# Expert weight streaming: new DRAM packing, new ring placement after the first pass, and paired gate/up loads

A Trainium2 kernel in raw Bass, reviewed for correctness before it was run.

## The reference

~~~python
import math
import jax, jax.numpy as jnp
from jax import lax
import numpy as np
D_MODEL = 1024
BATCH = 1
SEQ = 512
DEPTH = 2
MIX_W = 768
XATT_HEADS = 4
XATT_DH = 64
XATT_W = XATT_HEADS * XATT_DH
MEM_LEN = 256
CONV_K = 3
ML_HEADS = 6
ML_DH = MIX_W // ML_HEADS
CHUNK = 128
D_IN_CONV = 3 * MIX_W + XATT_W
D_IN_MLSTM = 4 * MIX_W + 2 * ML_HEADS + XATT_W
N_CONV = (DEPTH + 1) // 2
N_MLSTM = DEPTH // 2
N_EXPERTS = 32
N_GROUPS = 8
EXPERTS_PER_GROUP = N_EXPERTS // N_GROUPS
TOP_K = 2
D_FF = 512
MOE_BLOCK = 128
ALPHA = (2.0 * DEPTH) ** 0.25
BETA = (8.0 * DEPTH) ** -0.25
LN_EPS = 1e-5
kernel_name = "hybrid_conv_mlstm_xattn_moe_deepnorm"
def layer_norm(x, g, b):
    xf = x.astype(jnp.float32)
    mu = jnp.mean(xf, axis=-1, keepdims=True)
    var = jnp.mean(jnp.square(xf - mu), axis=-1, keepdims=True)
    return ((xf - mu) * lax.rsqrt(var + LN_EPS) * g + b).astype(x.dtype)
def conv_mixer(x, w_in, conv_w):
    proj = x @ w_in
    bg = proj[..., :MIX_W]
    cg = proj[..., MIX_W:2 * MIX_W]
    xin = proj[..., 2 * MIX_W:3 * MIX_W]
    q_mem = proj[..., 3 * MIX_W:]
    u = cg * xin
    seq = u.shape[1]
    up = jnp.pad(u, ((0, 0), (CONV_K - 1, 0), (0, 0)))
    c = (conv_w[0] * up[:, 0:seq] + conv_w[1] * up[:, 1:seq + 1] + conv_w[2] * up[:, 2:seq + 2])
    return bg * c, q_mem
def mlstm_cell(q, k, v, log_i, log_f):
    nb, nh, seq, dh = q.shape
    nc = seq // CHUNK
    q = q.reshape(nb, nh, nc, CHUNK, dh)
    k = k.reshape(nb, nh, nc, CHUNK, dh)
    v = v.reshape(nb, nh, nc, CHUNK, dh)
    log_i = log_i.reshape(nb, nh, nc, CHUNK)
    log_f = log_f.reshape(nb, nh, nc, CHUNK)
    b = jnp.cumsum(log_f, axis=-1)
    g = b[..., -1]
    a = g[..., None] - b + log_i
    def step(carry, inp):
        c_st, n_st, m_st = carry
        kc, vc, ac, gc = inp
        m_new = jnp.maximum(gc + m_st, ac.max(-1))
        decay = jnp.exp(gc + m_st - m_new)
        w = jnp.exp(ac - m_new[..., None])
        c_new = decay[..., None, None] * c_st + jnp.einsum('bhl,bhld,bhle->bhde', w, kc, vc)
        n_new = decay[..., None] * n_st + jnp.einsum('bhl,bhld->bhd', w, kc)
        return (c_new, n_new, m_new), (c_st, n_st, m_st)
    init = (jnp.zeros((nb, nh, dh, dh), jnp.float32),
            jnp.zeros((nb, nh, dh), jnp.float32),
            jnp.zeros((nb, nh), jnp.float32))
    xs = (jnp.moveaxis(k, 2, 0), jnp.moveaxis(v, 2, 0), jnp.moveaxis(a, 2, 0), jnp.moveaxis(g, 2, 0))
    _, (c_prev, n_prev, m_prev) = lax.scan(step, init, xs)
    c_prev = jnp.moveaxis(c_prev, 0, 2)
    n_prev = jnp.moveaxis(n_prev, 0, 2)
    m_prev = jnp.moveaxis(m_prev, 0, 2)
    causal = jnp.tril(jnp.ones((CHUNK, CHUNK), dtype=bool))
    d = jnp.where(causal, b[..., :, None] - b[..., None, :] + log_i[..., None, :], -jnp.inf)
    inter = b + m_prev[..., None]
    m_t = jnp.maximum(d.max(-1), inter)
    s = jnp.einsum('bhcld,bhcsd->bhcls', q, k) * jnp.exp(d - m_t[..., None])
    w_inter = jnp.exp(inter - m_t)
    num = (jnp.einsum('bhcls,bhcsd->bhcld', s, v)
           + w_inter[..., None] * jnp.einsum('bhcld,bhcde->bhcle', q, c_prev))
    den = s.sum(-1) + w_inter * jnp.einsum('bhcld,bhcd->bhcl', q, n_prev)
    h = num / jnp.maximum(jnp.abs(den), jnp.exp(-m_t))[..., None]
    return h.reshape(nb, nh, seq, dh)
def mlstm_mixer(x, w_in, gate_b, norm_g):
    nb, seq, _ = x.shape
    proj = x @ w_in
    o0 = 4 * MIX_W
    def heads(t):
        return t.reshape(nb, seq, ML_HEADS, ML_DH).transpose(0, 2, 1, 3).astype(jnp.float32)
    q = heads(proj[..., 0:MIX_W])
    k = heads(proj[..., MIX_W:2 * MIX_W]) * (ML_DH ** -0.5)
    v = heads(proj[..., 2 * MIX_W:3 * MIX_W])
    o_gate = proj[..., 3 * MIX_W:4 * MIX_W]
    log_i = (proj[..., o0:o0 + ML_HEADS] + gate_b[:ML_HEADS]).astype(jnp.float32).transpose(0, 2, 1)
    log_f = jax.nn.log_sigmoid((proj[..., o0 + ML_HEADS:o0 + 2 * ML_HEADS]
                                + gate_b[ML_HEADS:]).astype(jnp.float32)).transpose(0, 2, 1)
    q_mem = proj[..., o0 + 2 * ML_HEADS:]
    h = mlstm_cell(q, k, v, log_i, log_f)
    mu = jnp.mean(h, axis=-1, keepdims=True)
    var = jnp.mean(jnp.square(h - mu), axis=-1, keepdims=True)
    h = ((h - mu) * lax.rsqrt(var + LN_EPS)).transpose(0, 2, 1, 3).reshape(nb, seq, MIX_W)
    h = (h * norm_g).astype(x.dtype)
    return jax.nn.sigmoid(o_gate) * h, q_mem
def cross_attention(q_mem, mem, w_kv):
    nb, seq, _ = q_mem.shape
    kv = mem @ w_kv
    k = kv[..., :XATT_W].reshape(nb, -1, XATT_HEADS, XATT_DH)
    v = kv[..., XATT_W:].reshape(nb, -1, XATT_HEADS, XATT_DH)
    q = q_mem.reshape(nb, seq, XATT_HEADS, XATT_DH)
    s = jnp.einsum('bshd,bmhd->bhsm', q, k).astype(jnp.float32) * (XATT_DH ** -0.5)
    p = jax.nn.softmax(s, axis=-1).astype(v.dtype)
    return jnp.einsum('bhsm,bmhd->bshd', p, v).reshape(nb, seq, XATT_W)
def grouped_moe(x2, router_w, router_b, w_gate, w_up, w_down):
    n_tok, d = x2.shape
    scores = jax.nn.sigmoid((x2 @ router_w).astype(jnp.float32))
    sel = (scores + router_b).reshape(n_tok, N_GROUPS, EXPERTS_PER_GROUP)
    group_score = lax.top_k(sel, TOP_K)[0].sum(-1)
    _, g_idx = lax.top_k(group_score, 1)
    in_group = jnp.take_along_axis(sel, g_idx[:, :, None], axis=1)[:, 0]
    _, local = lax.top_k(in_group, TOP_K)
    expert = g_idx * EXPERTS_PER_GROUP + local
    gates = jnp.take_along_axis(scores, expert, axis=1)
    gates = gates / gates.sum(-1, keepdims=True)
    n_asg = n_tok * TOP_K
    e_flat = expert.reshape(n_asg)
    tok_flat = jnp.repeat(jnp.arange(n_tok, dtype=jnp.int32), TOP_K)
    g_flat = gates.reshape(n_asg)
    counts = jax.ops.segment_sum(jnp.ones((n_asg,), jnp.int32), e_flat, num_segments=N_EXPERTS)
    padded = (counts + MOE_BLOCK - 1) // MOE_BLOCK * MOE_BLOCK
    pad_end = jnp.cumsum(padded)
    pad_start = pad_end - padded
    start = jnp.cumsum(counts) - counts
    order = jnp.argsort(e_flat)
    e_sorted = e_flat[order]
    dest = pad_start[e_sorted] + (jnp.arange(n_asg, dtype=jnp.int32) - start[e_sorted])
    n_rows = ((n_asg + MOE_BLOCK - 1) // MOE_BLOCK + N_EXPERTS) * MOE_BLOCK
    n_blocks = n_rows // MOE_BLOCK
    tok_buf = jnp.zeros((n_rows,), jnp.int32).at[dest].set(tok_flat[order])
    gate_buf = jnp.zeros((n_rows,), x2.dtype).at[dest].set(g_flat[order].astype(x2.dtype))
    block_start = jnp.arange(n_blocks, dtype=jnp.int32) * MOE_BLOCK
    block_expert = jnp.clip(jnp.searchsorted(pad_end, block_start, side='right'), 0, N_EXPERTS - 1)
    xb = x2[tok_buf].reshape(n_blocks, MOE_BLOCK, d)
    def expert_block(args):
        xblk, e = args
        h = jax.nn.silu(xblk @ w_gate[e]) * (xblk @ w_up[e])
        return h @ w_down[e]
    yb = lax.map(expert_block, (xb, block_expert)).reshape(n_rows, d)
    return jnp.zeros_like(x2).at[tok_buf].add(yb * gate_buf[:, None])
def setup_inputs(seed: int = 0) -> dict:
    key = jax.random.key(seed)
    ks = jax.random.split(key, 20)
    f32 = jnp.float32
    nrm = lambda k, s, sc: jax.random.normal(k, s, f32) * sc
    gate_i = nrm(ks[5], (N_MLSTM, ML_HEADS), 0.1)
    gate_f = jax.random.uniform(ks[6], (N_MLSTM, ML_HEADS), f32, 3.0, 6.0)
    return {
        "x": nrm(ks[0], (BATCH, SEQ, D_MODEL), 1.0),
        "mem": nrm(ks[1], (BATCH, MEM_LEN, D_MODEL), 1.0),
        "conv_w_in": nrm(ks[2], (N_CONV, D_MODEL, D_IN_CONV), D_MODEL ** -0.5),
        "conv_w": nrm(ks[3], (N_CONV, CONV_K, MIX_W), CONV_K ** -0.5),
        "mlstm_w_in": nrm(ks[4], (N_MLSTM, D_MODEL, D_IN_MLSTM), D_MODEL ** -0.5),
        "mlstm_gate_b": jnp.concatenate([gate_i, gate_f], axis=-1),
        "mlstm_norm_g": 1.0 + nrm(ks[7], (N_MLSTM, MIX_W), 0.02),
        "w_kv_mem": nrm(ks[8], (DEPTH, D_MODEL, 2 * XATT_W), D_MODEL ** -0.5),
        "w_out": nrm(ks[9], (DEPTH, MIX_W + XATT_W, D_MODEL), (MIX_W + XATT_W) ** -0.5 * BETA),
        "ln1_g": 1.0 + nrm(ks[10], (DEPTH, D_MODEL), 0.02),
        "ln1_b": nrm(ks[11], (DEPTH, D_MODEL), 0.02),
        "ln2_g": 1.0 + nrm(ks[12], (DEPTH, D_MODEL), 0.02),
        "ln2_b": nrm(ks[13], (DEPTH, D_MODEL), 0.02),
        "router_w": nrm(ks[14], (D_MODEL, N_EXPERTS), D_MODEL ** -0.5),
        "router_b": nrm(ks[15], (N_EXPERTS,), 0.01),
        "w_gate": nrm(ks[16], (DEPTH, N_EXPERTS, D_MODEL, D_FF), D_MODEL ** -0.5),
        "w_up": nrm(ks[17], (DEPTH, N_EXPERTS, D_MODEL, D_FF), D_MODEL ** -0.5),
        "w_down": nrm(ks[18], (DEPTH, N_EXPERTS, D_FF, D_MODEL), D_FF ** -0.5 * BETA),
    }
def reference(x, mem, conv_w_in, conv_w, mlstm_w_in, mlstm_gate_b, mlstm_norm_g, w_kv_mem, w_out,
              ln1_g, ln1_b, ln2_g, ln2_b, router_w, router_b, w_gate, w_up, w_down):
    nb, seq, d = x.shape
    for i in range(DEPTH):
        j = i // 2
        if i % 2 == 0:
            h_loc, q_mem = conv_mixer(x, conv_w_in[j], conv_w[j])
        else:
            h_loc, q_mem = mlstm_mixer(x, mlstm_w_in[j], mlstm_gate_b[j], mlstm_norm_g[j])
        h_mem = cross_attention(q_mem, mem, w_kv_mem[i])
        y = jnp.concatenate([h_loc, h_mem], axis=-1) @ w_out[i]
        x = layer_norm(ALPHA * x + y, ln1_g[i], ln1_b[i])
        m = grouped_moe(x.reshape(nb * seq, d), router_w, router_b,
                        w_gate[i], w_up[i], w_down[i]).reshape(nb, seq, d)
        x = layer_norm(ALPHA * x + m, ln2_g[i], ln2_b[i])
    return x
_drawn_inputs = setup_inputs
def setup_inputs(seed=0):
    import zlib
    import numpy as np
    out = dict(_drawn_inputs(seed))
    spreads = {}
    factors = {'mlstm_norm_g': 3.743}
    for name, (base, spread) in spreads.items():
        noise = np.random.default_rng([zlib.crc32(name.encode()), seed]).standard_normal(out[name].shape)
        drawn = base * np.exp(spread * noise) if base else spread * noise
        out[name] = __import__('jax').numpy.asarray(drawn.astype(out[name].dtype))
    for name, factor in factors.items():
        out[name] = (out[name] * factor).astype(out[name].dtype)
    return out
~~~

## The kernel before

This version passed the check below.

Parts that the change does not touch are left out, as marked.

~~~python
import concourse.bass as bass
from concourse import mybir
from contextlib import ExitStack
F32 = mybir.dt.float32
F32R = mybir.dt.float32r
BF16 = mybir.dt.bfloat16
I32 = mybir.dt.int32
U32 = mybir.dt.uint32
ALU = mybir.AluOpType
ACT = mybir.ActivationFunctionType
AX = mybir.AxisListType
P = 128
D_MODEL = 1024
SEQ = 512
DEPTH = 2
MIX_W = 768
XATT_HEADS = 4
XATT_DH = 64
XATT_W = XATT_HEADS * XATT_DH
MEM_LEN = 256
ML_HEADS = 6
ML_DH = MIX_W // ML_HEADS
CHUNK = 128
N_CHUNKS = SEQ // CHUNK
N_EXPERTS = 32
N_GROUPS = 8
PER_GROUP = N_EXPERTS // N_GROUPS
D_FF = 512
ALPHA = (2.0 * DEPTH) ** 0.25
LN_EPS = 1e-5
TT = SEQ // P
KT = D_MODEL // P
MT = MEM_LEN // P
BLK = 64
RING = 3
W_UNIT = 4096
W_EXP = 3 * W_UNIT
UNITS = 3 * RING + 1
STREAM = [("gu", 0, 0), ("gu", 0, 1)]
for _e in range(1, N_EXPERTS):
    STREAM += [("gu", _e, 0), ("gu", _e, 1), ("dn", _e - 1, 0)]
STREAM += [("dn", N_EXPERTS - 1, 0)]
SLOTS = 128
BIG = 1e30
SMALLS = 352
GATE_ROWS = 96 + ML_HEADS
PLACE = (0, 1, 2, 5, 4, 6, 8, 7, 3, 9)
EARLY = (0, 0)
HALVED = 2
class Chain:
    def __init__(self, sem):
        self.sem, self.n = sem, 0
    def bind(self, eng):
        self.eng = eng
    def then(self, ins):
        ins.then_inc(self.sem, 1)
        self.n += 1
        self.eng.wait_ge(self.sem, self.n)
def build_trunk(nc, x, xT_in, memT_in, conv_slabs, conv_qm, mlstm_w_in, smalls, w_kv_mem, w_out,
                ln1_g, ln1_b, ln2_g, ln2_b, w_pack, out):
    ctx = ExitStack()
    with ctx:
        phase_sems = []
        def sb(name, shape, dt=F32, at=ctx):
            return at.enter_context(nc.sbuf_tensor(name, shape, dt))
        def sem(name, at=ctx):
            if at is ctx:
                return ctx.enter_context(nc.semaphore(name))
            handle = nc.alloc_semaphore(name=name)
            phase_sems.append(handle)
            return handle
        def end_phase():
            nc.clear_and_free_semaphores(list(phase_sems))
            phase_sems.clear()
            nc.all_engine_barrier()
        ring_at = -(-nc.sbuf_base // 32) * 32
        ring = sb("ring", [P, RING * W_EXP])
        x_sb = sb("x_sb", [P, TT, D_MODEL])
        xT_at = -(-nc.sbuf_base // 32) * 32
        xT = sb("xT", [P, KT, SEQ])
        ident = sb("ident", [P, P])
        future_big = sb("future_big", [P, P])
        before = sb("before", [P, P], BF16)
        ones_bf = sb("ones_bf", [P, P], BF16)
        ones_f = sb("ones_f", [P, P])
        ahead = sb("ahead", [P, PER_GROUP, PER_GROUP])
        zero_bf = sb("zero_bf", [P, 1], BF16)
        row_of_block = sb("row_of_block", [P, BLK])
        down_from_32 = sb("down_from_32", [P, N_EXPERTS])
        row1_of_slot = sb("row1_of_slot", [P, SLOTS])
        row1_of_block = sb("row1_of_block", [P, BLK])
        tok_code = sb("tok_code", [P, TT, 2], BF16)
        half_of_row = sb("half_of_row", [P, 1])
        stats, mv = sb("stats", [P, TT, 2, 6]), sb("mv", [P, TT, 4])
        eps_col = sb("eps_col", [P, 1])
        smalls_sb = sb("smalls_sb", [P, SMALLS])
        router_sb = smalls_sb[:, 0:256].rearrange("p (k e) -> p k e", k=KT)
        router_bias = smalls_sb[:, 256:288]
        conv_taps = smalls_sb[:, 288:306].rearrange("p (j f) -> p j f", j=3)
        norm_g_sb = smalls_sb[:, 306:312]
        gate_bias = smalls_sb[0:32 + ML_HEADS, 312:313]
        ln1_cols = smalls_sb[:, 320:352].rearrange("p (m l k) -> p m l k", m=2, l=DEPTH)
        kv_sb = sb("kv_sb", [P, 2, 512])
        kmT, vm = (kv_sb[:, i, :].rearrange("p (j m) -> p j m", j=2) for i in range(2))
# ... lines 105 to 111 left out
        bank = [ctx.enter_context(nc.psum_tensor(f"bank{i}", [P, 512], F32)) for i in range(8)]
        R0, R1, R2 = (ring[:, i * W_EXP:(i + 1) * W_EXP] for i in range(RING))
        w_out_sb = R2[:, 0:8192]
        headsT = R2[:, 8192:12288].rearrange("p (k s) -> p k s", k=KT)
        x1_dram = [nc.dram_tensor(f"x1_rows_{l}", [2 * SEQ, D_MODEL // 2], F32, kind="Internal").ap()
                   for l in range(DEPTH)]
        x2_dram = nc.dram_tensor("x2_rows", [SEQ, D_MODEL], F32, kind="Internal").ap()
        top_dram = nc.dram_tensor("top_rows", [N_CHUNKS, ML_HEADS * P], F32, kind="Internal").ap()
        dve_chain, act_chain, pool_chain = (Chain(sem(n)) for n in ("dve_chain", "act_chain", "pool_chain"))
        const_ready = sem("const_ready")
        in_x, in_mem, in_small = sem("in_x"), sem("in_mem"), sem("in_small")
        in_xT = [sem(f"in_xT{i}") for i in range(4)]
        in_w_out = [sem(f"in_w_out{l}") for l in range(DEPTH)]
        in_w_out1 = sem("in_w_out1_first")
        in_slab, in_w = ([sem(f"{n}{i}") for i in range(2)] for n in ("in_slab", "in_w"))
        in_first = [sem(f"in_first{i}") for i in range(4)]
        in_kv, in_qm = [sem(f"in_kv{l}") for l in range(DEPTH)], sem("in_qm")
        in_mem2 = sem("in_mem2")
        in_kv_half = [in_kv[1], sem("in_kv1_values")]
        in_unit = [None] * DEPTH
        def place_of(kind, e, h=0):
            n = STREAM.index((kind, e, h))
            return PLACE[n % UNITS], n // UNITS
        def unit(i):
            if i == 3 * RING:
                return xT[:, :, :].rearrange("p k s -> p (k s)")
            return ring[:, i * W_UNIT:(i + 1) * W_UNIT]
        def gate_up_view(i):
            return unit(i).rearrange("p (c f x) -> p c f x", c=4, f=2)
        def down_view(i):
            return unit(i).rearrange("p (f c d) -> p f c d", f=2, c=2)
        def load_unit(eng, l, n):
            kind, e, h = STREAM[n]
            at = PLACE[n % UNITS]
            eng.dma_start(unit(at), w_pack[l, e, 2 if kind == "dn" else h]).then_inc(in_unit[l][at], 16)
        def load_half(eng, l, n, a):
            kind, e, h = STREAM[n]
            at, z = PLACE[n % UNITS], slice(W_UNIT // 2 * a, W_UNIT // 2 * (a + 1))
            eng.dma_start(unit(at)[:, z], w_pack[l, e, 2 if kind == "dn" else h][:, z]).then_inc(in_unit[l][at], 16)
        def unit_landed(eng, l, kind, e, h=0):
            i, use = place_of(kind, e, h)
            by_halves = use and i in PLACE[:HALVED]
            eng.wait_ge(in_unit[l][i], 16 * (use + (2 if by_halves else 1)))
        def halves_at(name, shape, hi_at, lo_at):
            return [nc.alloc_sbuf_tensor_at(f"{name}_{part}", shape, F32R, offset=at)
                    for part, at in (("hi", hi_at), ("lo", lo_at))]
        class Attention:
            def __init__(self, tag, at, qmT, kT, v, probs, probsT, vec):
                self.qmT, self.kT, self.v, self.probs, self.probsT = qmT, kT, v, probs, probsT
                self.top, self.total, self.inv = vec
                self.scored, self.maxed, self.exped, self.normed, self.turned, self.copied, self.valued, self.out = (
                    sem(f"att_{n}_{tag}", at) for n in ("scored", "maxed", "exped", "normed", "turned", "copied",
                                                        "valued", "out"))
                self.banks = ((bank[6], bank[7]), (bank[0], bank[1]))
            def scores(self, j, t):
                return self.banks[j][t // 2][:, (t % 2) * 256:(t % 2) * 256 + 256]
            def pe(self, pe, step, p):
                rows = [slice(64 * j, 64 * j + 64) for j in range(2)]
                if step == "S":
                    if p:
                        pe.wait_ge(self.copied, 4 * p)
                    for t in range(TT):
                        for j in range(2):
                            last = nc.tensor.matmul(self.scores(j, t), self.qmT[rows[j], p, t * P:(t + 1) * P],
# ... lines 176 to 195 left out
            def dve(self, dve, step, p):
                if step == "S":
# ... lines 198 to 200 left out
                    for j in range(2):
                        for b in range(2):
                            last = nc.vector.tensor_reduce(self.top[:, 4 * j + 2 * b:4 * j + 2 * b + 2],
                                                           self.banks[j][b][:, :].rearrange("p (t m) -> p t m", t=2),
                                                           AX.X, ALU.max)
                    dve_chain.then(last)
                    nc.vector.tensor_scalar(self.top[:, 8:16], self.top[:, 0:8], -XATT_DH ** -0.5, None,
# ... lines 208 to 236 left out
        def std_of_tile(act, t, var_ready, std_ready):
            act.wait_ge(var_ready, t + 1)
            nc.scalar.activation(mv[:, t, 3:4], mv[:, t, 1:2], ACT.Sqrt, bias=eps_col[:, :]).then_inc(std_ready, 1)
        x2_half = halves_at("x2_half", [P, KT, SEQ], xT_at, ring_at + 4 * 2 * W_EXP)
        w1_half = [halves_at(f"w1_half{i}", [P, KT * P], ring_at + 4 * o, ring_at + 4 * o + 4096)
                   for i, o in enumerate((8192, 10240, 2 * W_EXP + 4096, 2 * W_EXP + 6144))]
        W1_EARLY = 2
# ... lines 244 to 247 left out
        def conv_blocks(ph, pad, onehot, ln_rows):
# ... lines 249 to 280 left out
            UB = 3
# ... lines 282 to 303 left out
            def first_weights(eng, b):
                eng.wait_ge(in_first[b], 16)
                return slab[0][:, 0, 4 * b:4 * b + 4, :]
            def place_free(eng, i):
                if i >= 3:
                    eng.wait_ge(projected, units.index(pieces[i - 3]) + 1)
            def evacuated(eng, n):
                upto = units[:n + 1]
# ... lines 312 to 351 left out
            def conv_sp(sp):
# ... lines 353 to 371 left out
                sp.dma_start(wqm, conv_qm.rearrange("p (k n) -> p k n", k=KT)).then_inc(in_qm, 16)
                sp.dma_start(x_sb[:, :, :], x[0].rearrange("(t p) d -> p t d", p=P)).then_inc(in_x, 16)
                load_slab(2)
                sp.wait_ge(projected, units.index(("vm", 0, 1)) + 1)
                sp.dma_start(w_out_sb, w_out[0]).then_inc(in_w_out[0], 16)
                for f in range(3, MIX_W // P):
# ... lines 378 to 521 left out
            def products_done(eng):
                eng.wait_ge(projected, len(units))
            def all_read(eng):
                evacuated(eng, len(units) - 1)
# ... lines 526 to 560 left out
        def out_blocks(l, ph, mem_l, pad, ln_rows, conv, xgT0, ln2_rows, xturned, xcopied, stored, indexed):
# ... lines 562 to 580 left out
            CODE_BANK, FIRST_BANK, T_BANK, GW_BANK = bank[1], bank[2:4], bank[6:8], bank[6]
            CODES, PICKED, POS_AT = 2 + PER_GROUP, N_EXPERTS + N_GROUPS, 256
# ... lines 583 to 588 left out
            def out_sp(sp):
                if conv:
                    conv["taps_done"](sp)
                for row, dst in ((ln1_g, ln_g), (ln1_b, ln_b)):
                    sp.dma_start(dst[:, :], row[l].unsqueeze(0).broadcast_to([P, D_MODEL])).then_inc(in_ln, 16)
                if conv:
                    conv["products_done"](sp)
# ... lines 596 to 601 left out
                for t in range(TT - 1):
# ... lines 603 to 606 left out
                    sp.dma_start(x1_dram[l].rearrange("(t p h) d -> p t (h d)", t=TT, h=2)[:, t, :],
                                 x_sb[:, t, :]).then_inc(stored, 16)
                sp.wait_ge(b_done, TT)
                for n in (8, 9):
                    load_unit(sp, l, n)
                sp.wait_ge(normed, TT)
            def out_pe(pe):
                first_ks = range(KT if conv else 6)
                def project(o, n, t, k, first=False):
                    (w_hi, w_lo), (h_hi, h_lo) = ((a[:, k, :] for a in w_half[n]), (a[:, k, t * P:(t + 1) * P] for a in h_half))
                    for i, (a, b) in enumerate(((h_hi, w_hi), (h_lo, w_hi), (h_hi, w_lo))):
# ... lines 618 to 658 left out
                def route(t, b):
# ... lines 660 to 667 left out
                    if b:
                        last.then_inc(routed, 1)
                def count(t):
                    pe.wait_ge(chosen, t + 1)
                    for q in range(t + 1):
# ... lines 673 to 766 left out
            def out_act(act):
# ... lines 768 to 807 left out
                act.dma_start(x1_dram[l].rearrange("(t p h) d -> p t (h d)", t=TT, h=2)[:, TT - 1, :],
                              x_sb[:, TT - 1, :]).then_inc(stored, 16)
            def out_dve(dve):
                then = dve_chain.then
                V = nc.vector
                def residual(o, t, n, done):
                    half = x_sb[:, t, n * 512:(n + 1) * 512]
                    V.scalar_tensor_tensor(half, half, ALPHA, o[:, :], ALU.mult, ALU.add).then_inc(done, 1)
                def finish_sum(t):
                    xt, m = x_sb[:, t, :], mv[:, t, :]
# ... lines 818 to 840 left out
                def choose(t):
# ... lines 842 to 858 left out
                    V.scalar_tensor_tensor(in_groups(taken[:, t, 0:N_EXPERTS]), in_groups(rank[:, :]), 1.5,
                                           gsum[:, :].unsqueeze(2).broadcast_to([P, N_GROUPS, PER_GROUP]),
                                           ALU.is_lt, ALU.mult).then_inc(chosen, 1)
                def place(t):
                    dve.wait_ge(counted, t + 1)
                    dve.wait_ge(chosen, t + 1)
# ... lines 865 to 918 left out
                then(V.tensor_reduce(slot_pos[:, :, :], codes[:, :, :, 2:CODES].rearrange("p g t c -> p g c t"), AX.X, ALU.add))
                V.tensor_reduce(most[:, 0:1], totals[:, 0:N_EXPERTS], AX.X, ALU.max)
                then(V.tensor_reduce(most[:, 1:2], totals[:, N_EXPERTS:PICKED], AX.X, ALU.max))
                then(V.scalar_tensor_tensor(most[:, 2:3], most[:, 1:2], float(BLK - SLOTS), most[:, 0:1], ALU.add, ALU.max))
                then(V.tensor_copy(most_rows[0:1, 0:1], most[0:1, 2:3]))
            return out_sp, out_pe, code_rows, out_act, out_dve
# ... lines 925 to 937 left out
        def expert_phase(l, mem_l):
            ph = ExitStack()
            ph.callback(end_phase)
            last_layer = l == DEPTH - 1
            with ph:
                s = lambda n: sem(f"{n}_{l}", ph)
                xg = [x_sb[:, i, :] for i in range(3)]
                spent = mem_l["onehot"][:, :, :, :].rearrange("p t g r -> p (t g r)").bitcast(F32)
                xgT = [a.rearrange("p (k r) -> p k r", k=KT) for a in (kv_sb[:, :, :].rearrange("p i x -> p (i x)"), spent[:, 0:1024])]
                gateT = [x_sb[:, 3, 256 * i:256 * (i + 1)].rearrange("p (j r) -> p j r", j=2) for i in range(2)]
                pick = [x_sb[:, 3, 512 + 256 * i:768 + 256 * i].rearrange("p (j r) -> p j r", j=PER_GROUP) for i in range(2)]
                pad = sb(f"pad_{l}", [P, 2560], at=ph)
                ln_rows = sb(f"ln1_rows_{l}", [P, 2 * D_MODEL], at=ph)
                ln_g, ln_b = ln_rows[:, 0:D_MODEL], ln_rows[:, D_MODEL:2 * D_MODEL]
                if l == 0:
                    conv_sp, conv_pool, conv_pe, conv_act, conv_dve, conv = conv_blocks(ph, pad, mem_l["onehot"][:, :, :, :], ln_rows)
# ... lines 954 to 969 left out
                half_read = s("p2_half_read")
                in_unit[l] = [s(f"in_unit_{i}") for i in range(UNITS)]
                back = [s(f"p3_back{t}") for t in range(TT)]
                ln_spread, ln_copied = s("p2_ln_spread"), s("p2_ln_copied")
# ... lines 974 to 976 left out
                X_BANK, H_BANK, GU_BANK, Y_BANK, ACC = bank[0], bank[1], bank[2:4], bank[4:6], bank[6:8]
                LN_BANK = (bank[7], bank[5])
                onehot, parts = mem_l["onehot"], mem_l["gate_parts"]
                x1_rows = x1_dram[l].rearrange("(s h) d -> s (h d)", h=2)
                to_rows = out[0] if last_layer else x2_dram
                LAST = N_EXPERTS - 1
                wkv = R2[:, 4096:8192].rearrange("p (h k n) -> p h k n", h=2, k=KT)
                memT = spent.rearrange("p (k m) -> p k m", k=KT)
                by_tile = lambda a, t, b: a[:, 4 * b:4 * b + 4, t * P:(t + 1) * P]
                turn_bank = lambda t, b: bank[(0, 6, 2, 4)[t] + b]
                in_bank = lambda t, b: turn_bank(t, b)[:, :].rearrange("p (k s) -> p k s", k=4)
                later_sp, later_pool, later_pe, later_act, later_dve = later_blocks(
                    l, ph, x1_rows, to_rows, ln_g, ln_b, scattered, acc_read)
                out_sp, out_pe, code_rows, out_act, out_dve = out_blocks(
                    l, ph, mem_l, pad, ln_rows, conv, xgT[0], (ln_g, ln_b), xturned, xcopied, stored, indexed)
                with nc.Block() as block:
                    @block.sync
                    def _(sp):
                        def unit_free(n):
                            kind, e, h = STREAM[n]
                            if kind == "gu":
                                sp.wait_ge(gu_done, 2 * e + h + 1)
                            else:
                                sp.wait_ge(y_done, e + 1)
                        def vacated(place):
                            unit_free(max(n for n in range(len(STREAM)) if PLACE[n % UNITS] == place))
                        if l == 0:
                            conv_sp(sp)
                        out_sp(sp)
                        for row, dst in ((ln2_g, ln_g), (ln2_b, ln_b)):
                            sp.dma_start(dst[0:1, :], row[l].unsqueeze(0)).then_inc(in_ln, 16)
                        for n in range(UNITS, UNITS + HALVED):
                            sp.wait_ge(half_read, n - UNITS + 1)
                            load_half(sp, l, n, 0)
                            unit_free(n - UNITS)
                            load_half(sp, l, n, 1)
                        for n in range(UNITS + HALVED, len(STREAM) - 2):
                            unit_free(n - UNITS)
                            load_unit(sp, l, n)
                        for i, e in enumerate((LAST - 1, LAST)):
                            at, _ = place_of("dn", e)
                            unit_free(len(STREAM) - 2 + i - UNITS)
                            for f, done in ((0, in_unit[l][at]), (1, last_dn[i])):
                                sp.dma_start(down_view(at)[:, f], w_pack[l, e, 2].rearrange("p (f c d) -> p f c d", f=2, c=2)[:, f]
                                             ).then_inc(done, 16)
                        if not last_layer:
                            vacated(7)
                            sp.dma_start(wkv[:, 0], w_kv_mem[1].rearrange("p (h k n) -> p h k n", h=2, k=KT)[:, 0]
                                         ).then_inc(in_kv_half[0], 16)
                            sp.wait_ge(gu_done, 2 * N_EXPERTS)
                            sp.dma_start(memT, memT_in.rearrange("p (k m) -> p k m", k=KT)).then_inc(in_mem2, 16)
                            sp.dma_start(wkv[:, 1], w_kv_mem[1].rearrange("p (h k n) -> p h k n", h=2, k=KT)[:, 1]
                                         ).then_inc(in_kv_half[1], 16)
                            vacated(0)
                            load_mlstm_slab(sp, 0)
                        later_sp(sp)
                        for i in range(3):
                            sp.wait_ge(scattered[i], 16 * len(range(i, N_GROUPS, 3)))
                        if not last_layer:
                            for t in range(TT):
                                sp.dma_start(x_sb[:, t, :], x2_dram[t * P:(t + 1) * P, :]).then_inc(back[t], 16)
                            vacated(1)
                            load_mlstm_slab(sp, 1)
                    @block.gpsimd
                    def _(pool):
                        def gather(g):
                            if g >= 3:
                                pool.wait_ge(scattered[g % 3], 16 * (g // 3))
                            nc.gpsimd.indirect_dma_start(xg[g % 3], None, x1_rows,
                                                         bass.IndirectOffsetOnAxis(ap=tok_of_slot[:, g:g + 1], axis=0),
                                                         bounds_check=SEQ - 1, oob_is_err=False
                                                         ).then_inc(gathered[g % 3], 16)
# ... lines 1049 to 1055 left out
                        for g in range(N_GROUPS):
                            pool.wait_ge(normed, g + 1)
                            nc.gpsimd.indirect_dma_start(to_rows,
                                                         bass.IndirectOffsetOnAxis(ap=tok_of_slot[:, g:g + 1], axis=0),
                                                         xg[g % 3], None, bounds_check=SEQ - 1, oob_is_err=False
                                                         ).then_inc(scattered[g % 3], 16)
# ... lines 1062 to 1065 left out
                    def _(pe):
# ... lines 1067 to 1079 left out
                        def gate_up(e, halves=(0, 1)):
                            if e >= 2:
                                pe.wait_ge(hid_done, e - 1)
                            for h in halves:
                                pe.wait_ge(xcopied, h + 1 if e == 0 else 2 * (e // 2) + 2)
                                unit_landed(pe, l, "gu", e, h)
                                gu = gate_up_view(place_of("gu", e, h)[0])
                                for c in range(4):
                                    for f in range(2):
                                        last = nc.tensor.matmul(GU_BANK[e % 2][64 * f:64 * f + 64, :],
                                                                xgT[e // 2 % 2][:, 4 * h + c, 64 * (e % 2):64 * (e % 2) + 64],
                                                                gu[:, c, f, :], start=(h == 0 and c == 0), stop=(h == 1 and c == 3))
                                    if c == 1 and 2 * e + h < HALVED:
                                        last.then_inc(half_read, 1)
                                last.then_inc(gu_done, 1)
# ... lines 1095 to 1285 left out
                    def _(dve):
                        dve_chain.bind(dve)
                        then = dve_chain.then
                        V = nc.vector
# ... lines 1290 to 1373 left out
                        later_dve(dve)
                        if not last_layer:
                            for j in range(3):
                                V.memset(by_k(w1_half[0][0])[:, :, 32 * j + ML_HEADS:32 * j + 32].bitcast(F32), 0.0)
# ... lines 1378 to 1389 left out
        def later_blocks(l, ph, x1_rows, to_rows, ln_g, ln_b, scattered, acc_read):
# ... lines 1391 to 1418 left out
                            if begin:
                                begin(b)
                            with eng.Fori(0, N_EXPERTS) as e:
                                step(e, b * N_EXPERTS + e, b)
                            eng.nop()
                        with eng.Else():
                            eng.nop()
                    if after:
                        after()
                    eng.nop()
                with eng.Else():
                    eng.nop()
            def later_sp(sp):
                def before():
                    for i in range(3):
                        sp.wait_ge(scattered[i], 16 * len(range(i, N_GROUPS, 3)))
                    for t in range(TT):
                        sp.dma_start(x_sb[:, t, :], x1_rows[t * P:(t + 1) * P, :]).then_inc(again, 16)
                def step(e, n, b):
                    sp.wait_ge(y_done, n + 1)
                    for h, done in ((0, in_gu1), (1, in_gu1), (2, in_dn1)):
                        sp.dma_start(unit(3 + h), w_pack[l, bass.ds(e, 1), h].rearrange("o p x -> p (o x)")).then_inc(done, 16)
                def after():
                    for t in range(TT):
                        sp.wait_ge(normed, t + 1)
                        sp.dma_start(to_rows[t * P:(t + 1) * P, :], x_sb[:, t, :]).then_inc(put, 16)
                    sp.wait_ge(put, 16 * TT)
                turns(sp, step, before=before, after=after)
            def later_pool(pool):
                def step(e, n, b):
                    pool.wait_ge(xturned, n + 1)
                    pool.wait_ge(code_read, n + 1)
                    nc.gpsimd.tensor_tensor(rows_idx, idx, no_rows, ALU.add).then_inc(indexed, 1)
                    pool.drain()
                    nc.gpsimd.indirect_dma_start(xg, None, x1_dram[l],
                                                 bass.IndirectOffsetOnAxis(ap=rows_idx, axis=0)).then_inc(gathered, 16)
                turns(pool, step)
            def later_pe(pe):
                def before():
                    pe.wait_ge(acc_read, N_GROUPS)
                    for free in (y_done, xturned, combined):
                        pe.sem_inc(free, 1)
                def step(e, n, b):
# ... lines 1462 to 1478 left out
                    pe.wait_ge(in_gu1, 32 * (n + 1))
                    gu, dn = (gate_up_view(3), gate_up_view(4)), down_view(5)
                    for h in range(2):
                        for c in range(4):
                            for f in range(2):
                                last = nc.tensor.matmul(bank[2][64 * f:64 * f + 64, :], xgT[:, c, 64 * h:64 * h + 64],
                                                        gu[h][:, c, f, :],
                                                        start=(h == 0 and c == 0), stop=(h == 1 and c == 3))
                    last.then_inc(gu_done, 1)
# ... lines 1488 to 1493 left out
                    for f in range(2):
                        for c in range(2):
                            for m in range(2):
                                last = nc.tensor.matmul(bank[4][64 * m:64 * m + 64, :], hidT[:, c, 64 * f:64 * f + 64],
                                                        dn[:, f, c, 512 * m:512 * m + 512],
                                                        start=(f == 0 and c == 0), stop=(f == 1 and c == 1))
                    last.then_inc(y_done, 1)
# ... lines 1501 to 1517 left out
            def later_dve(dve):
                V = nc.vector
# ... lines 1520 to 1579 left out
        def mlstm_phase():
            ph = ExitStack()
            ph.callback(end_phase)
            HD = ML_DH + 1
            with ph:
# ... lines 1585 to 1634 left out
                IN_CELL = len(pieces) - 1
# ... lines 1636 to 1665 left out
                def read_out(eng, m):
                    by = results[m][3]
                    eng.wait_ge(by_act if by else by_dve, sum(z[3] == by for z in results[:m + 1]))
                def bank_free(eng, m):
                    for q in range(m - 1, -1, -1):
# ... lines 1671 to 1683 left out
                with nc.Block() as block:
# ... lines 1685 to 1694 left out
                    def _(sp):
                        for i in range(2, len(slabs)):
# ... lines 1697 to 1700 left out
                            if i == len(slabs) - 1:
                                sp.wait_ge(top_out, 16)
                                sp.wait_ge(att.valued, 2)
                                for c in range(N_CHUNKS):
                                    sp.dma_start(ex_rows[c], top_dram[c].unsqueeze(0).broadcast_to([P, ML_HEADS * P])).then_inc(in_top, 16)
                            sp.wait_ge(w_lo_ready, max(j for j in range(len(pieces)) if slab_of(j) == i - 2) + 1 - W1_EARLY)
                            load_mlstm_slab(sp, i)
                        sp.wait_ge(w_lo_ready, pieces.index(("wide", 9)) + 1 - W1_EARLY)
# ... lines 1709 to 1835 left out
                    def _(dve):
                        dve_chain.bind(dve)
                        then = dve_chain.then
                        V = nc.vector
                        m = 0
                        for st in split_script:
# ... lines 1842 to 1868 left out
                            elif kind == "gates":
# ... lines 1870 to 1878 left out
                                dve.wait_ge(by_dve, 1)
                                V.scalar_tensor_tensor(t_row, log_f, -1.0, log_f, ALU.mult, ALU.max).then_inc(g_abs, 1)
                                dve.wait_ge(g_exp, 1)
                                then(V.scalar_tensor_tensor(log_f, log_f, 0.0, t_row, ALU.min, ALU.subtract))
# ... lines 1883 to 1912 left out
        def cell_phase(ph, locals_of):
# ... lines 1914 to 1918 left out
            HD = ML_DH + 1
# ... lines 1920 to 1933 left out
            W_COL, EM_COL, WS_COL = 0, 64, 96
            with nc.Block() as block:
                @block.sync
                def _(sp):
                    sp.wait_ge(o_done, N_CHUNKS)
                    sp.dma_start(unit(6)[:, 0:6 * 512], w_out[1, :, 0:6 * 512]).then_inc(in_w_out1, 16)
                    sp.dma_start(unit(7), w_out[1, :, W_UNIT:2 * W_UNIT]).then_inc(in_w_out[1], 16)
                @block.gpsimd
                def _(pool):
# ... lines 1943 to 2082 left out
                def _(dve):
                    dve_chain.bind(dve)
                    then = dve_chain.then
                    V = nc.vector
# ... lines 2087 to 2199 left out
                    norm_last_two()
        for l in range(DEPTH):
            route = ExitStack()
            expert_phase(l, route_memory(l, route))
# ... lines 2204 to 2206 left out
_INS = ['x', 'xT', 'memT', 'conv_slabs', 'conv_qm', 'mlstm_w_in', 'smalls', 'w_kv_mem', 'w_out',
        'ln1_g', 'ln1_b', 'ln2_g', 'ln2_b', 'w_pack']
def kernel(**inputs):
    import numpy as _np
    import concourse.bacc as _bacc
    from concourse.bass_utils import run_bass_kernel_spmd as _run
    nc = _bacc.Bacc("TRN2", target_bir_lowering=False, num_devices=1, dynamic_dma_scratch_size=4096)
    given = {name: _np.asarray(a) for name, a in inputs.items()}
    def by_partition(a):
        return a.reshape(KT, P, -1).transpose(1, 0, 2)
    laid = {name: given[name] for name in ('x', 'ln1_g', 'ln1_b', 'ln2_g', 'ln2_b')}
    laid['xT'] = by_partition(given['x'][0].T).reshape(P, KT * SEQ)
    laid['memT'] = by_partition(given['mem'][0].T).reshape(P, KT * MEM_LEN)
    conv_w = by_partition(given['conv_w_in'][0])
    laid['conv_slabs'] = _np.stack([_np.stack([conv_w[:, :, j * MIX_W + f * P:j * MIX_W + (f + 1) * P] for j in (1, 2, 0)], axis=1)
                                    for f in range(MIX_W // P)]).reshape(MIX_W // P, P, 3 * KT * P)
    laid['conv_qm'] = conv_w[:, :, 3 * MIX_W:].reshape(P, KT * XATT_W)
    ml_w = by_partition(given['mlstm_w_in'][0])
    laid['mlstm_w_in'] = _np.concatenate([ml_w[:, :, 512 * i:512 * (i + 1)].reshape(P, KT * 512) for i in range(6)]
                                         + [ml_w[:, :, 4 * MIX_W:].reshape(P, -1)], axis=1)
    laid['w_kv_mem'] = _np.stack([_np.concatenate([by_partition(w[:, z:z + 256]).reshape(P, -1) for z in (0, 256)], axis=1)
                                  for w in given['w_kv_mem']])
    laid['w_out'] = _np.stack([by_partition(w).reshape(P, KT, 2, 512).transpose(0, 2, 1, 3).reshape(P, -1) for w in given['w_out']])
    small = _np.zeros((P, SMALLS), _np.float32)
    small[:, 0:256] = by_partition(given['router_w']).reshape(P, -1)
    small[:, 256:288] = given['router_b'][None, :]
    small[:, 288:306] = given['conv_w'][0].reshape(3, MIX_W // P, P).transpose(2, 0, 1).reshape(P, -1)
    small[:, 306:312] = given['mlstm_norm_g'][0].reshape(ML_HEADS, P).T
    for j in range(2):
        small[32 * j:32 * j + ML_HEADS, 312] = given['mlstm_gate_b'][0][j * ML_HEADS:(j + 1) * ML_HEADS]
    for i, name in enumerate(('ln1_g', 'ln1_b')):
        at = 320 + DEPTH * KT * i
        small[:, at:at + DEPTH * KT] = given[name].reshape(DEPTH, KT, P).transpose(2, 0, 1).reshape(P, -1)
    laid['smalls'] = small
    pack = _np.empty((DEPTH, N_EXPERTS, 3, P, W_UNIT), _np.float32)
    gu = pack[:, :, 0:2].reshape(DEPTH, N_EXPERTS, 2, P, 4, 2, 2, 256)
    for m, name in enumerate(('w_gate', 'w_up')):
        w = _np.asarray(inputs[name]).reshape(DEPTH, N_EXPERTS, 2, 4, P, 2, 256)
        gu[:, :, :, :, :, :, m] = w.transpose(0, 1, 2, 4, 3, 5, 6)
    w = _np.asarray(inputs['w_down']).reshape(DEPTH, N_EXPERTS, 2, 2, P, D_MODEL)
    pack[:, :, 0:2] = gu.reshape(DEPTH, N_EXPERTS, 2, P, W_UNIT)
    pack[:, :, 2] = w.transpose(0, 1, 4, 2, 3, 5).reshape(DEPTH, N_EXPERTS, P, W_UNIT)
    laid['w_pack'] = pack
    arrays, args = {}, []
    for name in _INS:
        a = _np.ascontiguousarray(laid[name])
        arrays[f"in_{name}"] = a
        args.append(nc.dram_tensor(f"in_{name}", a.shape, mybir.dt.from_np(a.dtype), kind="ExternalInput").ap())
    out = nc.dram_tensor("out", (1, SEQ, D_MODEL), F32, kind="ExternalOutput").ap()
    build_trunk(nc, *args, out)
    r = _run(nc, [arrays], core_ids=[0])
    return r.results[0]["out"]
~~~

## The change

The change streams both gate/up units of an expert with one 4 MiB DMA where two 2 MiB DMAs were issued before. To allow this, the host packs each expert's three units side by side within a partition, `xT` moves next to the ring so that a `units` view covers all ten places, and places from the second pass on follow an order in which most gate/up pairs are adjacent. Landing counts and place release are now derived from the `PLACE` table instead of from `n % UNITS`.

~~~diff
--- before.py
+++ after.py
@@ -35,19 +35,27 @@
 RING = 3
 W_UNIT = 4096
 W_EXP = 3 * W_UNIT
 UNITS = 3 * RING + 1
+HALVED = 2
 STREAM = [("gu", 0, 0), ("gu", 0, 1)]
 for _e in range(1, N_EXPERTS):
     STREAM += [("gu", _e, 0), ("gu", _e, 1), ("dn", _e - 1, 0)]
 STREAM += [("dn", N_EXPERTS - 1, 0)]
 SLOTS = 128
 BIG = 1e30
 SMALLS = 352
 GATE_ROWS = 96 + ML_HEADS
-PLACE = (0, 1, 2, 5, 4, 6, 8, 7, 3, 9)
+FIRST_PLACES = (0, 1, 2, 5, 4, 6, 8, 7, 3, 9)
+PLACES = (0, 1, 2, 4, 5, 6, 7, 8, 9, 3)
+PLACE = FIRST_PLACES + PLACES * (-(-len(STREAM) // UNITS) - 1)
+PAIRED = [n for n in range(14, len(STREAM) - 4) if STREAM[n][0] == "gu" and STREAM[n][2] == 0 and PLACE[n + 1] == PLACE[n] + 1]
+def landing(n):
+    first = n - 1 if n - 1 in PAIRED else n
+    at = PLACE[first]
+    counts = [16 * (2 if UNITS <= m < UNITS + HALVED else 1) for m in range(first + 1) if PLACE[m] == at and m - 1 not in PAIRED]
+    return at, sum(counts)
 EARLY = (0, 0)
-HALVED = 2
 class Chain:
     def __init__(self, sem):
         self.sem, self.n = sem, 0
     def bind(self, eng):
@@ -74,11 +82,12 @@
             phase_sems.clear()
             nc.all_engine_barrier()
         ring_at = -(-nc.sbuf_base // 32) * 32
         ring = sb("ring", [P, RING * W_EXP])
-        x_sb = sb("x_sb", [P, TT, D_MODEL])
         xT_at = -(-nc.sbuf_base // 32) * 32
         xT = sb("xT", [P, KT, SEQ])
+        units = nc.alloc_sbuf_tensor_at("units", [P, UNITS, W_UNIT], F32, offset=ring_at)
+        x_sb = sb("x_sb", [P, TT, D_MODEL])
         ident = sb("ident", [P, P])
         future_big = sb("future_big", [P, P])
         before = sb("before", [P, P], BF16)
         ones_bf = sb("ones_bf", [P, P], BF16)
@@ -130,9 +139,9 @@
         in_kv_half = [in_kv[1], sem("in_kv1_values")]
         in_unit = [None] * DEPTH
         def place_of(kind, e, h=0):
             n = STREAM.index((kind, e, h))
-            return PLACE[n % UNITS], n // UNITS
+            return PLACE[n], n
         def unit(i):
             if i == 3 * RING:
                 return xT[:, :, :].rearrange("p k s -> p (k s)")
             return ring[:, i * W_UNIT:(i + 1) * W_UNIT]
@@ -141,18 +150,21 @@
         def down_view(i):
             return unit(i).rearrange("p (f c d) -> p f c d", f=2, c=2)
         def load_unit(eng, l, n):
             kind, e, h = STREAM[n]
-            at = PLACE[n % UNITS]
-            eng.dma_start(unit(at), w_pack[l, e, 2 if kind == "dn" else h]).then_inc(in_unit[l][at], 16)
+            at = PLACE[n]
+            eng.dma_start(unit(at), w_pack[l, e, :, 2 if kind == "dn" else h]).then_inc(in_unit[l][at], 16)
+        def load_pair(eng, l, n):
+            _, e, _ = STREAM[n]
+            at = PLACE[n]
+            eng.dma_start(units[:, at:at + 2, :], w_pack[l, e, :, 0:2]).then_inc(in_unit[l][at], 16)
         def load_half(eng, l, n, a):
             kind, e, h = STREAM[n]
-            at, z = PLACE[n % UNITS], slice(W_UNIT // 2 * a, W_UNIT // 2 * (a + 1))
-            eng.dma_start(unit(at)[:, z], w_pack[l, e, 2 if kind == "dn" else h][:, z]).then_inc(in_unit[l][at], 16)
+            at, z = PLACE[n], slice(W_UNIT // 2 * a, W_UNIT // 2 * (a + 1))
+            eng.dma_start(unit(at)[:, z], w_pack[l, e, :, 2 if kind == "dn" else h][:, z]).then_inc(in_unit[l][at], 16)
         def unit_landed(eng, l, kind, e, h=0):
-            i, use = place_of(kind, e, h)
-            by_halves = use and i in PLACE[:HALVED]
-            eng.wait_ge(in_unit[l][i], 16 * (use + (2 if by_halves else 1)))
+            at, count = landing(place_of(kind, e, h)[1])
+            eng.wait_ge(in_unit[l][at], count)
         def halves_at(name, shape, hi_at, lo_at):
             return [nc.alloc_sbuf_tensor_at(f"{name}_{part}", shape, F32R, offset=at)
                     for part, at in (("hi", hi_at), ("lo", lo_at))]
         class Attention:
@@ -998,27 +1010,35 @@
                                 sp.wait_ge(gu_done, 2 * e + h + 1)
                             else:
                                 sp.wait_ge(y_done, e + 1)
                         def vacated(place):
-                            unit_free(max(n for n in range(len(STREAM)) if PLACE[n % UNITS] == place))
+                            unit_free(max(n for n in range(len(STREAM)) if PLACE[n] == place))
+                        def place_free(n):
+                            unit_free(max(m for m in range(n) if PLACE[m] == PLACE[n]))
                         if l == 0:
                             conv_sp(sp)
                         out_sp(sp)
                         for row, dst in ((ln2_g, ln_g), (ln2_b, ln_b)):
                             sp.dma_start(dst[0:1, :], row[l].unsqueeze(0)).then_inc(in_ln, 16)
                         for n in range(UNITS, UNITS + HALVED):
                             sp.wait_ge(half_read, n - UNITS + 1)
                             load_half(sp, l, n, 0)
-                            unit_free(n - UNITS)
+                            place_free(n)
                             load_half(sp, l, n, 1)
                         for n in range(UNITS + HALVED, len(STREAM) - 2):
-                            unit_free(n - UNITS)
-                            load_unit(sp, l, n)
+                            if n - 1 in PAIRED:
+                                continue
+                            place_free(n)
+                            if n in PAIRED:
+                                place_free(n + 1)
+                                load_pair(sp, l, n)
+                            else:
+                                load_unit(sp, l, n)
                         for i, e in enumerate((LAST - 1, LAST)):
                             at, _ = place_of("dn", e)
-                            unit_free(len(STREAM) - 2 + i - UNITS)
+                            place_free(len(STREAM) - 2 + i)
                             for f, done in ((0, in_unit[l][at]), (1, last_dn[i])):
-                                sp.dma_start(down_view(at)[:, f], w_pack[l, e, 2].rearrange("p (f c d) -> p f c d", f=2, c=2)[:, f]
+                                sp.dma_start(down_view(at)[:, f], w_pack[l, e, :, 2].rearrange("p (f c d) -> p f c d", f=2, c=2)[:, f]
                                              ).then_inc(done, 16)
                         if not last_layer:
                             vacated(7)
                             sp.dma_start(wkv[:, 0], w_kv_mem[1].rearrange("p (h k n) -> p h k n", h=2, k=KT)[:, 0]
@@ -1436,9 +1456,9 @@
                         sp.dma_start(x_sb[:, t, :], x1_rows[t * P:(t + 1) * P, :]).then_inc(again, 16)
                 def step(e, n, b):
                     sp.wait_ge(y_done, n + 1)
                     for h, done in ((0, in_gu1), (1, in_gu1), (2, in_dn1)):
-                        sp.dma_start(unit(3 + h), w_pack[l, bass.ds(e, 1), h].rearrange("o p x -> p (o x)")).then_inc(done, 16)
+                        sp.dma_start(unit(3 + h), w_pack[l, bass.ds(e, 1), :, h].rearrange("o p x -> p (o x)")).then_inc(done, 16)
                 def after():
                     for t in range(TT):
                         sp.wait_ge(normed, t + 1)
                         sp.dma_start(to_rows[t * P:(t + 1) * P, :], x_sb[:, t, :]).then_inc(put, 16)
@@ -2237,16 +2257,16 @@
     for i, name in enumerate(('ln1_g', 'ln1_b')):
         at = 320 + DEPTH * KT * i
         small[:, at:at + DEPTH * KT] = given[name].reshape(DEPTH, KT, P).transpose(2, 0, 1).reshape(P, -1)
     laid['smalls'] = small
-    pack = _np.empty((DEPTH, N_EXPERTS, 3, P, W_UNIT), _np.float32)
-    gu = pack[:, :, 0:2].reshape(DEPTH, N_EXPERTS, 2, P, 4, 2, 2, 256)
+    pack = _np.empty((DEPTH, N_EXPERTS, P, 3, W_UNIT), _np.float32)
+    gu = _np.empty((DEPTH, N_EXPERTS, 2, P, 4, 2, 2, 256), _np.float32)
     for m, name in enumerate(('w_gate', 'w_up')):
         w = _np.asarray(inputs[name]).reshape(DEPTH, N_EXPERTS, 2, 4, P, 2, 256)
         gu[:, :, :, :, :, :, m] = w.transpose(0, 1, 2, 4, 3, 5, 6)
     w = _np.asarray(inputs['w_down']).reshape(DEPTH, N_EXPERTS, 2, 2, P, D_MODEL)
-    pack[:, :, 0:2] = gu.reshape(DEPTH, N_EXPERTS, 2, P, W_UNIT)
-    pack[:, :, 2] = w.transpose(0, 1, 4, 2, 3, 5).reshape(DEPTH, N_EXPERTS, P, W_UNIT)
+    pack[:, :, :, 0:2] = gu.reshape(DEPTH, N_EXPERTS, 2, P, W_UNIT).transpose(0, 1, 3, 2, 4)
+    pack[:, :, :, 2] = w.transpose(0, 1, 4, 2, 3, 5).reshape(DEPTH, N_EXPERTS, P, W_UNIT)
     laid['w_pack'] = pack
     arrays, args = {}, []
     for name in _INS:
         a = _np.ascontiguousarray(laid[name])
~~~

## The check

The check is the build for the chip, then a run in the instruction-level simulator with its race detector on. The run must end, and the outputs must be finite and agree with the reference within bounds. The ways it can end:

A. it passes
B. a data race: two accesses to the same memory (SBUF, PSUM or DRAM) that nothing orders, a PSUM bank conflict among them
C. a semaphore race: a wait that different increments can meet, or an increment or clear that is not ordered with a wait and can change what the wait sees
D. deadlock or hang: instructions wait on each other for ever, whether the build finds the cycle, the simulator stops, or the run times out
E. NaN or inf turns up in an output or on the way
F. wrong values: finite, but they differ from the reference by more than the check allows
G. a read of memory that was never written or still holds another tile's data, or an access out of bounds
H. the build refuses the kernel: no space, an operand or instruction that the hardware rules do not allow, or a check of the builder such as low-precision accumulation
I. the chip stops the program with an error

## The review, before the run

**Placement table.** `STREAM` has 96 entries: gu(e,h) at 3e-1+h for e ≥ 1, dn(e) at 3e+4 up to dn(30) at 94, and dn(31) at 95. `PLACE` has 10 + 9·10 = 100 entries, so every index exists. Each block of ten is a permutation of 0..9. The first ten places are unchanged, so the early loads in `out_blocks` see no difference.

**Pairs.** `PAIRED` admits n = 3e-1 from 14 to 89 where the residue mod 10 is 0, 1, 3, 4, 5, 6 or 7. Residues 2 (2→4), 8 (9→3) and 9 (3→0) stay single. n = 11 is adjacent to 12 but is excluded by the start at 14, which keeps the halved load separate. n = 92 is also excluded.

**Reuse of a place.** `place_free(n)` takes the latest earlier n with the same place, which also holds at the seam between the two orders. n = 13 waits for 4, 14 for 3, 15 for 5, 17 for 6, 18 for 9 and 19 for 8. A pair calls it for both n and n+1 before `load_pair`. Each release is `gu_done` or `y_done` from the PE, which waited for landing first, so both WAR and WAW are ordered.

**Deadlock.** A pair needs at most stream item n-8 consumed, and all items below n are already issued. Consumption in stream order cannot wait on the pair itself.

**Semaphore counts.** A pair adds 16 to the first place's semaphore only. `landing` skips entries with `m - 1 in PAIRED` and maps the second half to the first's place. Halved n = 10 and 11 give 16 + 32 = 48, matching one load and two halves. n = 94 and 95 add 16 here and 16 on `last_dn`. The skip in the load loop leaves no unit out: 12..93 are covered once each.

**Shared semaphore, the doubtful place.** For n = 20 the pair fills places 0 and 1, and n = 30 is a single load into place 0 on the same semaphore. Load 30 may be issued once gu(7,0) is done, while the PE's second wait, for gu(7,1), is still ahead. That wait was already met by load 20 on the same engine. Load 30's increments follow load 20's through PE and `gu_done`, so the count cannot be reached by other increments.

**The `units` view.** `ring` takes 147456 bytes per partition, a multiple of 32, so `xT` now starts at place 9 exactly. Pair (8,9), used at n = 17, therefore lands in unit 8 and `xT`. `x_sb` moves behind `xT`. Visible aliases use only `ring_at` and `xT_at`, and stay inside `ring` and `xT`. `conv_blocks` uses its own list called `units`, indexed by `pieces`, so it should not disturb `load_pair`'s closure.

**Tail of layer 0.** Last users are place 0: 90, place 1: 91, place 2: 92, place 6: 95, all unchanged. Place 7 ends at 86, gu(29,0), and `vacated(7)` follows the table. dn(30) moves from place 4 to 5; no visible early writer touches place 5. `later_sp` uses units 3..5 only after all scatters.

**Host layout.** `pack` is (DEPTH, E, P, 3, 4096). The gate/up transpose (0,1,3,2,4) and the down assignment have matching shapes. All visible `w_pack` indexings moved to `[l, e, :, h]`. The dynamic form keeps the expert stride of 3·P·4096. A pair's row is 32 KiB contiguous on both sides, the size the existing `w_out[0]` load already uses.

**Numerics and initialisation.** The matmuls, their order and their operands are unchanged. Every place is fully written before its landing count.

The least trust goes to the semaphore that now covers two waits per pair, and to code outside the shown parts that might depend on the old last occupant of places 3, 4, 5, 8 or 9.

Chances: A 85%, B 4%, C 3%, D 2%, E 1%, F 2%, G 1%, H 2%, I 0%.

Forecast: A.

## The result

The version read memory that it had not written, or went out of bounds.

~~~text
RuntimeError: Attempt to read data for sbuf tensor ring (id: 6) accessed memory that's potentially conflicting with
  - units_49 (line 88, 
~~~

## The repair

A later version passed the same check. Against the failing version:

~~~diff
--- before.py
+++ after.py
@@ -76,22 +76,22 @@
                 return ctx.enter_context(nc.semaphore(name))
             handle = nc.alloc_semaphore(name=name)
             phase_sems.append(handle)
             return handle
         def end_phase():
             nc.clear_and_free_semaphores(list(phase_sems))
             phase_sems.clear()
             nc.all_engine_barrier()
         ring_at = -(-nc.sbuf_base // 32) * 32
-        ring = sb("ring", [P, RING * W_EXP])
-        xT_at = -(-nc.sbuf_base // 32) * 32
-        xT = sb("xT", [P, KT, SEQ])
-        units = nc.alloc_sbuf_tensor_at("units", [P, UNITS, W_UNIT], F32, offset=ring_at)
+        ring = sb("ring", [P, UNITS * W_UNIT])
+        xT_at = ring_at + 4 * RING * W_EXP
+        xT = nc.alloc_sbuf_tensor_at("xT", [P, KT, SEQ], F32, offset=xT_at)
+        units = ring[:, :].rearrange("p (i x) -> p i x", x=W_UNIT)
         x_sb = sb("x_sb", [P, TT, D_MODEL])
         ident = sb("ident", [P, P])
         future_big = sb("future_big", [P, P])
         before = sb("before", [P, P], BF16)
         ones_bf = sb("ones_bf", [P, P], BF16)
         ones_f = sb("ones_f", [P, P])
         ahead = sb("ahead", [P, PER_GROUP, PER_GROUP])
         zero_bf = sb("zero_bf", [P, 1], BF16)
         row_of_block = sb("row_of_block", [P, BLK])
@@ -136,20 +136,18 @@
         in_first = [sem(f"in_first{i}") for i in range(4)]
         in_kv, in_qm = [sem(f"in_kv{l}") for l in range(DEPTH)], sem("in_qm")
         in_mem2 = sem("in_mem2")
         in_kv_half = [in_kv[1], sem("in_kv1_values")]
         in_unit = [None] * DEPTH
         def place_of(kind, e, h=0):
             n = STREAM.index((kind, e, h))
             return PLACE[n], n
         def unit(i):
-            if i == 3 * RING:
-                return xT[:, :, :].rearrange("p k s -> p (k s)")
             return ring[:, i * W_UNIT:(i + 1) * W_UNIT]
         def gate_up_view(i):
             return unit(i).rearrange("p (c f x) -> p c f x", c=4, f=2)
         def down_view(i):
             return unit(i).rearrange("p (f c d) -> p f c d", f=2, c=2)
         def load_unit(eng, l, n):
             kind, e, h = STREAM[n]
             at = PLACE[n]
             eng.dma_start(unit(at), w_pack[l, e, :, 2 if kind == "dn" else h]).then_inc(in_unit[l][at], 16)
~~~

## Which parts matter

Each of these was run through the same check:

- only the part of the repair at lines 85 to 88 (from `ring = sb("ring", [P, RING * W_EXP])`) of the failing version: read memory that it had not written, or went out of bounds ("RuntimeError: Attempt to read data for sbuf tensor xT_49 (id: 7) accessed memory that's potentially conflicting with /   - ring (line 73, ")
- only the part of the repair at lines 145 to 146 (from `if i == 3 * RING:`) of the failing version: was refused by the build ("IndexError: slice (Some(36864), Some(40960), None) for dimension 1 is out of range [0, 36864] for [128, 36864] /   line 1017, in _: out_sp(sp) /   line 621, in out_sp: load_unit(sp, l, n)")

## Why

**The fault.** The new loader writes through one tensor and the matmuls read the same bytes through another. `load_pair` issues `eng.dma_start(units[:, at:at + 2, :], w_pack[l, e, :, 0:2])`. Here `units` is a separate allocation laid over the ring: `units = nc.alloc_sbuf_tensor_at("units", [P, UNITS, W_UNIT], F32, offset=ring_at)`. The PE reads with `gu = gate_up_view(place_of("gu", e, h)[0])`, which goes through `unit(i)` and returns `ring[:, i * W_UNIT:(i + 1) * W_UNIT]`, or a view of `xT` for place 9.

The simulator records which tensor bytes belong to and refuses a matmul's read of bytes that still belong to another one. After a pair lands, its bytes belong to `units`. A read under the name `ring` is then refused, which is the message: a read "for sbuf tensor ring (id: 6)" conflicts with "units_49 (line 88, ". Line 88 is the `units` allocation.

**Which read.** `PAIRED` starts at 14. `STREAM[14]` is `("gu", 5, 0)`, and `PLACE[14]` and `PLACE[15]` are 5 and 6, so it is the first pair. The first read to meet such bytes should be `gate_up(5)` in layer 0, reading place 5 through `ring`. The printed message is cut before it names an instruction, so this is counted from the code and not shown.

**Why the version before passed.** `load_unit` and `load_half` write through `unit(at)`, the same handle that the matmul reads. Other aliases over the ring, such as `w1_half`, already existed. An overlap alone is therefore not refused; the trouble is writing under one name and reading under the other.

**The repair.** Its first part enlarges `ring` to `UNITS * W_UNIT`, makes `units` a rearranged view of it, and turns `xT` into the alias placed over the end. A pair's write now belongs to `ring`, which matches the reads of places 0 to 8.

Alone, that part fails on place 9. `unit(9)` still returns `xT`, while pairs on places 8 and 9 write through `ring`. The first such pair is item 17, `("gu", 6, 0)`. The run of this part shows the mirrored message: a read of `xT_49` conflicts with `ring`.

The second part drops the `if i == 3 * RING:` branch, so place 9 is written and read through `ring` too. Alone, it is refused at build: `unit(9)` asks for 36864 to 40960 of a ring that ends at 36864. The traceback passes through `load_unit` in `out_sp`, and of items 8 and 9 loaded there, item 9 is the one with place 9. Both parts are needed, and together they pass.

**Cure or silence.** The repair changes names, not bytes. `xT_at` becomes `ring_at + 4 * RING * W_EXP`, which is 147456 bytes past `ring_at`. That is where `xT` stood before, and `x_sb` still follows. The placement table, `PAIRED`, `landing`, `place_free`, the semaphore counts and the host packing are the same in the passing version, so none of them had to change. The repair removes the checker's objection by giving the simulator one owner for the streamed units, whose order was already kept by the landing semaphores and the place releases.

The evidence does not give the simulator's exact ownership rule, nor the instruction that stopped.

## On a chip

Probably only the checker objects: the DMA and the matmuls name the same addresses, and the PE waits on the pair's semaphore before it reads. The Trainium skill's page "SBUF — State Buffer" describes an engine operand as a start address with steps and counts, so a tensor's name has no place in it. The rest comes from the offsets in the code, and no run on a chip is shown.

## The review in hindsight

The review reached the right spot and asked there only about bytes. It wrote: "`xT` now starts at place 9 exactly. Pair (8,9), used at n = 17, therefore lands in unit 8 and `xT`." It also wrote: "Every place is fully written before its landing count." The first holds as byte arithmetic, and so does the second except for items 94 and 95, whose second halves signal `last_dn`, as the review itself noted. The unchecked assumption was that a write through `units` counts as a write to `ring` and `xT`.

Two visible places show that a pair is written and read through different allocations. `load_pair` writes `units[:, at:at + 2, :]`, a tensor from its own `alloc_sbuf_tensor_at`. `unit(i)`, which `gate_up_view` uses for the read, still returns a slice of `ring` or `xT`. `load_unit` and `load_half` both go through `unit(at)`, so of these three loaders the new one alone breaks the pairing of write handle and read handle. Asking which tensor last wrote these bytes, and under which name they are read, leads to letter G, which was given 1%.

The parts on release order, landing counts, the shared pair semaphore and the host layout were sound: the passing version keeps all of them unchanged.

## What to carry to other kernels

When a change adds a second tensor over memory already in use, list for each byte range the handle that writes it and the handle that reads it next. In this simulator, matching addresses and correct semaphores are not enough if the two handles are separate allocations. To cover several buffers with one access, allocate one tensor over the whole range and take views of it for both the write and the read, as the passing version does, and convert every accessor, including a special case for one slot.
